# Reordering of the latent-square stage across the Scalar, Vector and Tensor engines, and of the first token-form conversion in the MLP

A Trainium2 kernel in raw Bass, reviewed for correctness before it was run.

## The reference

~~~python
import jax, jax.numpy as jnp
from jax import lax
import numpy as np
D_MODEL = 1024
BATCH = 1
SEQ = 512
DEPTH = 1
A_HEADS = 8
A_HEAD_DIM = 64
A_WIDTH = A_HEADS * A_HEAD_DIM
Q_LORA_RANK = 256
IDX_HEADS = 4
IDX_DIM = 64
TOPK_MAX = 256
Q_BLOCK = 128
B_WIDTH = 512
B_EXPAND = 128
B_HEADS = B_WIDTH // B_EXPAND
B_HEAD_V = B_WIDTH // B_HEADS
CHUNK = 16
D_FF = 4 * D_MODEL
EPS = 1e-6
COL_SIZES = (Q_LORA_RANK, A_WIDTH, A_WIDTH, IDX_DIM, IDX_HEADS,
             B_WIDTH, B_WIDTH, B_WIDTH, B_WIDTH, D_MODEL, D_MODEL)
D_IN = sum(COL_SIZES)
kernel_name = 'hybrid_dsa_hgrn2_gated_block'
def rms_norm(x, g):
    xf = x.astype(jnp.float32)
    y = xf * lax.rsqrt(jnp.mean(xf * xf, axis=-1, keepdims=True) + EPS)
    return (y * g.astype(jnp.float32)).astype(x.dtype)
def split_cols(t, sizes):
    points, acc = [], 0
    for s in sizes[:-1]:
        acc += s
        points.append(acc)
    return jnp.split(t, points, axis=-1)
def dsa_attention(q, k, v, q_idx, k_idx, w_idx):
    B, L = q.shape[0], q.shape[1]
    topk = min(TOPK_MAX, L // 4)
    nblk = L // Q_BLOCK
    key_pos = jnp.arange(L)
    scale = A_HEAD_DIM ** -0.5
    idx_scale = (IDX_DIM ** -0.5) * (IDX_HEADS ** -0.5)
    k_idx_f = k_idx.astype(jnp.float32)
    def to_blocks(t):
        return t.reshape((B, nblk, Q_BLOCK) + t.shape[2:]).swapaxes(0, 1)
    def block(args):
        qb, qib, wb, start = args
        q_pos = start + jnp.arange(Q_BLOCK)
        causal = key_pos[None, :] <= q_pos[:, None]
        rel = jax.nn.relu(jnp.einsum('bthd,bsd->bths', qib.astype(jnp.float32), k_idx_f))
        score = jnp.einsum('bth,bths->bts', wb.astype(jnp.float32) * idx_scale, rel)
        score = jnp.where(causal[None], score, -jnp.inf)
        top_val, top_idx = lax.top_k(score, topk)
        valid = top_val > -jnp.inf
        kg = jax.vmap(lambda kb, ib: kb[ib])(k, top_idx)
        vg = jax.vmap(lambda vb, ib: vb[ib])(v, top_idx)
        logits = jnp.einsum('bthd,btkhd->bhtk', qb.astype(jnp.float32), kg.astype(jnp.float32)) * scale
        logits = jnp.where(valid[:, None], logits, -jnp.inf)
        p = jax.nn.softmax(logits, axis=-1)
        o = jnp.einsum('bhtk,btkhd->bthd', p, vg.astype(jnp.float32))
        return o.astype(q.dtype)
    starts = jnp.arange(nblk) * Q_BLOCK
    out = lax.map(block, (to_blocks(q), to_blocks(q_idx), to_blocks(w_idx), starts))
    return out.swapaxes(0, 1).reshape(B, L, A_WIDTH)
def hgrn2_chunkwise(q, f_logit, i, lb):
    B, L, H, dk = q.shape
    dv = i.shape[-1]
    n = L // CHUNK
    lbh = lb.reshape(H, dk).astype(jnp.float32)
    f = lbh + (1.0 - lbh) * jax.nn.sigmoid(f_logit.astype(jnp.float32))
    k = 1.0 - f
    log_f = jnp.log(f)
    def chunks(t):
        return t.reshape(B, n, CHUNK, H, t.shape[-1])
    qc, kc, vc, gc = chunks(q.astype(jnp.float32)), chunks(k), chunks(i.astype(jnp.float32)), chunks(log_f)
    b = jnp.cumsum(gc, axis=2)
    b_end = b[:, :, -1]
    causal = jnp.tril(jnp.ones((CHUNK, CHUNK), dtype=bool))
    diff = b[:, :, :, None] - b[:, :, None, :]
    decay = jnp.exp(jnp.where(causal[None, None, :, :, None, None], diff, -jnp.inf))
    attn = jnp.einsum('bnthd,bnshd,bntshd->bnhts', qc, kc, decay)
    o_intra = jnp.einsum('bnhts,bnshv->bnthv', attn, vc)
    kv = jnp.einsum('bnshd,bnshv->bnhdv', kc * jnp.exp(b_end[:, :, None] - b), vc)
    def step(S, inp):
        dec, upd = inp
        return dec[..., None] * S + upd, S
    S0 = jnp.zeros((B, H, dk, dv), jnp.float32)
    _, S_prev = lax.scan(step, S0, (jnp.exp(b_end).swapaxes(0, 1), kv.swapaxes(0, 1)))
    S_prev = S_prev.swapaxes(0, 1)
    o_inter = jnp.einsum('bnthd,bnhdv->bnthv', qc * jnp.exp(b), S_prev)
    return (o_intra + o_inter).reshape(B, L, H, dv)
def setup_inputs(seed: int = 0) -> dict:
    key = jax.random.key(seed)
    ks = jax.random.split(key, 24)
    f32 = jnp.float32
    def nrm(k, shape, fan_in):
        return jax.random.normal(k, shape, f32) * (fan_in ** -0.5)
    def gain(k, shape):
        return 1.0 + 0.05 * jax.random.normal(k, shape, f32)
    def bias(k, shape, s=0.01):
        return s * jax.random.normal(k, shape, f32)
    return {
        'x': jax.random.normal(ks[0], (BATCH, SEQ, D_MODEL), f32),
        'c': jax.random.normal(ks[1], (BATCH, D_MODEL), f32),
        'w_ada': nrm(ks[2], (DEPTH, D_MODEL, 6 * D_MODEL), D_MODEL),
        'b_ada': bias(ks[3], (DEPTH, 6 * D_MODEL), 0.02),
        'norm1_g': gain(ks[4], (DEPTH, D_MODEL)),
        'w_in': nrm(ks[5], (DEPTH, D_MODEL, D_IN), D_MODEL),
        'q_lat_norm_g': gain(ks[6], (DEPTH, Q_LORA_RANK)),
        'w_uq': nrm(ks[7], (DEPTH, Q_LORA_RANK, A_WIDTH), Q_LORA_RANK),
        'w_uq_idx': nrm(ks[8], (DEPTH, Q_LORA_RANK, IDX_HEADS * IDX_DIM), Q_LORA_RANK),
        'q_norm_g': gain(ks[9], (DEPTH, A_HEAD_DIM)),
        'k_norm_g': gain(ks[10], (DEPTH, A_HEAD_DIM)),
        'k_idx_norm_g': gain(ks[11], (DEPTH, IDX_DIM)),
        'hgrn_lb': 0.5 * jax.random.normal(ks[12], (DEPTH + 1, B_WIDTH), f32),
        'hgrn_o_norm_g': gain(ks[13], (DEPTH, B_WIDTH)),
        'w_proj_a': nrm(ks[14], (DEPTH, A_WIDTH, D_MODEL), A_WIDTH),
        'w_proj_b': nrm(ks[15], (DEPTH, B_WIDTH, D_MODEL), B_WIDTH),
        'w_out': nrm(ks[16], (DEPTH, D_MODEL, D_MODEL), D_MODEL),
        'norm2_g': gain(ks[17], (DEPTH, D_MODEL)),
        'w_mlp1': nrm(ks[18], (DEPTH, D_MODEL, D_FF), D_MODEL),
        'b_mlp1': bias(ks[19], (DEPTH, D_FF)),
        'w_mlp2': nrm(ks[20], (DEPTH, D_FF, D_MODEL), D_FF),
        'b_mlp2': bias(ks[21], (DEPTH, D_MODEL)),
    }
def reference(x, c, w_ada, b_ada, norm1_g, w_in, q_lat_norm_g, w_uq, w_uq_idx, q_norm_g, k_norm_g,
              k_idx_norm_g, hgrn_lb, hgrn_o_norm_g, w_proj_a, w_proj_b, w_out, norm2_g,
              w_mlp1, b_mlp1, w_mlp2, b_mlp2):
    B, L = x.shape[0], x.shape[1]
    lb_all = jnp.cumsum(jax.nn.softmax(hgrn_lb.astype(jnp.float32), axis=0), axis=0)
    c_act = jax.nn.silu(c)
    for l in range(DEPTH):
        mod = c_act @ w_ada[l] + b_ada[l]
        shift1, scale1, gate1, shift2, scale2, gate2 = jnp.split(mod, 6, axis=-1)
        h = rms_norm(x, norm1_g[l]) * (1.0 + scale1[:, None]) + shift1[:, None]
        proj = h @ w_in[l]
        (q_lat, a_k, a_v, k_idx, w_idx, b_q, b_f, b_i, b_g, gate_a, gate_b) = split_cols(proj, COL_SIZES)
        q_lat = rms_norm(q_lat, q_lat_norm_g[l])
        a_q = rms_norm((q_lat @ w_uq[l]).reshape(B, L, A_HEADS, A_HEAD_DIM), q_norm_g[l])
        a_k = rms_norm(a_k.reshape(B, L, A_HEADS, A_HEAD_DIM), k_norm_g[l])
        a_v = a_v.reshape(B, L, A_HEADS, A_HEAD_DIM)
        q_idx = (q_lat @ w_uq_idx[l]).reshape(B, L, IDX_HEADS, IDX_DIM)
        k_idx = rms_norm(k_idx, k_idx_norm_g[l])
        out_a = dsa_attention(a_q, a_k, a_v, q_idx, k_idx, w_idx)
        hq = jax.nn.silu(b_q).reshape(B, L, B_HEADS, B_EXPAND)
        hf = b_f.reshape(B, L, B_HEADS, B_EXPAND)
        hi = b_i.reshape(B, L, B_HEADS, B_HEAD_V)
        o_b = hgrn2_chunkwise(hq, hf, hi, lb_all[l]).astype(x.dtype)
        o_b = rms_norm(o_b, hgrn_o_norm_g[l].reshape(B_HEADS, B_HEAD_V)).reshape(B, L, B_WIDTH)
        out_b = o_b * jax.nn.silu(b_g)
        merged = jax.nn.sigmoid(gate_a) * (out_a @ w_proj_a[l]) + jax.nn.sigmoid(gate_b) * (out_b @ w_proj_b[l])
        x = x + gate1[:, None] * (merged @ w_out[l])
        h2 = rms_norm(x, norm2_g[l]) * (1.0 + scale2[:, None]) + shift2[:, None]
        y = jnp.square(jax.nn.relu(h2 @ w_mlp1[l] + b_mlp1[l])) @ w_mlp2[l] + b_mlp2[l]
        x = x + gate2[:, None] * y
    return x
_drawn_inputs = setup_inputs
def setup_inputs(seed=0):
    import zlib
    import numpy as np
    out = dict(_drawn_inputs(seed))
    spreads = {}
    factors = {'norm1_g': 3.087,
     'q_lat_norm_g': 7.025,
     'q_norm_g': 8.0,
     'k_norm_g': 8.0,
     'k_idx_norm_g': 7.707,
     'hgrn_lb': 5.504,
     'hgrn_o_norm_g': 4.594,
     'b_mlp1': 25.038,
     'b_mlp2': 199.248,
     'norm2_g': 4.742}
    for name, (base, spread) in spreads.items():
        noise = np.random.default_rng([zlib.crc32(name.encode()), seed]).standard_normal(out[name].shape)
        drawn = base * np.exp(spread * noise) if base else spread * noise
        out[name] = __import__('jax').numpy.asarray(drawn.astype(out[name].dtype))
    for name, factor in factors.items():
        out[name] = (out[name] * factor).astype(out[name].dtype)
    return out
~~~

## The kernel before

This version passed the check below.

Parts that the change does not touch are left out, as marked.

~~~python
from contextlib import ExitStack
import concourse.bass as bass
from concourse import mybir
F32 = mybir.dt.float32
F32R = mybir.dt.float32r
I8 = mybir.dt.int8
ALU = mybir.AluOpType
ACT = mybir.ActivationFunctionType
AXES = mybir.AxisListType
P = 128
WS = 4
EPS = 1e-6
MASKED = -3.0e38
TAKEN = -3.4028235e38
TAKEN_BELOW = -3.3e38
FORBID = -1.0e30
KC, TB, RC, AC, BH, IH, MH = 8, 4, 2, 4, 4, 4, 16
T, D, R, AW, HD, BW = 512, 1024, 256, 512, 64, 512
AH = AW // HD
TOPK = min(256, T // 4)
NA = 7
NR = 8
assert (KC * P, TB * P, RC * P, AC * P, BH * P, 2 * HD, TOPK) == (D, T, R, AW, BW, P, P)
V_G1, V_G2, V_QG = 8, 16, 24
V_B1 = 26
V_B2 = V_B1 + 2 * MH
V_BADA = V_B2 + KC
V_LB = V_BADA + 6 * KC
V_OG = V_LB + 2 * BH
V_HQ = V_OG + BH
V_HK = V_HQ + 1
V_KIG = V_HK + 1
N_COL = V_KIG + 8
U_UQI, U_V, U_UQ, U_B = 8, 9, 13, 14
U_M = U_B + 16
U_P = U_M + 2 * KC
U_O = U_P + KC
U_1 = [U_O + KC, U_O + KC + 2 * MH]
U_2 = [u + MH for u in U_1]
N_UNITS = U_2[1] + MH
def hybrid_block(nc, xt, c, cols, ada_t, w_units, out):
# ... lines 42 to 44 left out
    G = [0]
    for g in groups:
        G.append(G[-1] + g)
    E_O = G[U_P]
    E_1 = [E_O + KC, E_O + 2 * KC + MH]
    E_2 = [e + MH for e in E_1]
    T_U = 3 * KC
    xt_v = xt.rearrange("(j k p) t -> j p k t", p=P, k=2)
    out_v = out.rearrange("(m p) t -> m p t", p=P)
    with ExitStack() as ctx:
        base = -(-nc.sbuf_base // 32) * 32
        KB = 1024
# ... lines 57 to 66 left out
        RB = 96 * KB
# ... lines 68 to 73 left out
        RA = 128 * KB
# ... lines 75 to 85 left out
        RL = 168 * KB
        XR = 207 * KB
        kw = place("kw", RL, [P, T])
        lat_hi = place("lat_hi", RL + 4 * KB, [P, RC, T], F32R)
        lat_lo = place("lat_lo", RL + 8 * KB, [P, RC, T], F32R)
        kiT = place("kiT", RL + 12 * KB, [P, T])
        qiT = place("qiT", RL + 16 * KB, [P, RC, T])
        sq = place("sq", RL + 20 * KB, [P, 2, T])
        h_full = place("h_full", RL + 24 * KB, [P, 2, T])
        kw_sq = place("kw_sq", RL + 24 * KB, [P, T])
# ... lines 96 to 124 left out
        HF = T // 2
# ... lines 126 to 145 left out
        RC_ = 200 * KB
# ... lines 147 to 149 left out
        causal = place("causal", RC_ + 1536, [P, P])
        col = place("col", RC_ + 2048, [P, N_COL])
        mod = place("mod", RC_ + 3072, [P, 6 * KC])
        sc = place("sc", RC_ + 3072 + 192, [P, 64])
        wi_nat = place("wi_nat", RC_ + 3072 + 448, [P, TB, IH])
        top8 = place("top8", RC_ + 3072 + 512, [P, 3, 8])
        smx = place("smx", RC_ + 3072 + 608, [P, 3, AH, TB])
        lvl_mask = place("lvl_mask", RC_ + 3072 + 992, [P, 7, P], I8)
        A1, LBC, OML, XRS, LRS, KRS, LEPS = (sc[:, 0:8], sc[:, 8:12], sc[:, 12:16], sc[:, 16:20], sc[:, 20:24],
                                             sc[:, 24:28], sc[:, 28:32])
        GQK = sc[:, 32:33]
        EPSC = sc[:, 33:34]
        LBD = sc[:, 34:38]
        A2 = sc[:, 40:48]
        ORS = sc[:, 56:60]
        GB2 = sc[:, 48:56]
        KIG = col[0:HD, V_KIG:V_KIG + 1]
        SHIFT1, SCALE1, GATE1, SHIFT2, SCALE2, GATE2 = (mod[:, 8 * i:8 * i + 8] for i in range(6))
        bank = [ctx.enter_context(nc.psum_tensor(f"bank{i}", [P, T], F32)) for i in range(8)]
        def sem(name):
            return ctx.enter_context(nc.semaphore(name))
        c_loaded, col_loaded = sem("c_loaded"), sem("col_loaded")
        c_spread, cs_ready, cact_ready = sem("c_spread"), sem("cs_ready"), sem("cact_ready")
        x_loaded = [sem(f"x_loaded{i}") for i in range(KC // 2)]
        ada_loaded = [sem(f"ada_loaded{i}") for i in range(NR)]
        ada_used = sem("ada_used")
        ada2_loaded, ada2_used = [sem("ada2_loaded_even"), sem("ada2_loaded_odd")], sem("ada2_used")
        w_loaded = [sem(f"w_loaded{i}") for i in range(WS)]
        hi_ready, lo_ready = sem("hi_ready"), sem("lo_ready")
        ones_ready, consts_ready, consts_step = sem("ones_ready"), sem("consts_ready"), sem("consts_step")
        dve_own, act_own = sem("dve_own"), sem("act_own")
        lb_ready, gqk_ready = sem("lb_ready"), sem("gqk_ready")
        xsq_ready, xsq_added, xsq_summed, xroot_ready, xspread = (
            sem("xsq_ready"), sem("xsq_added"), sem("xsq_summed"), sem("xroot_ready"), sem("xspread"))
        a1_ready, xn_ready, hfull_ready = sem("a1_ready"), sem("xn_ready"), sem("hfull_ready")
        slice_done, a_done = sem("slice_done"), sem("a_done")
        lat_ready, latsq_ready, latsq_added = sem("lat_ready"), sem("latsq_ready"), sem("latsq_added")
        kw_ready, kwsq_ready, k_taken = sem("kw_ready"), sem("kwsq_ready"), sem("k_taken")
        ki_summed, ki_root, ki_spread, ki_ready = (sem("ki_summed"), sem("ki_root"), sem("ki_spread"),
                                                   sem("ki_ready"))
        lat_summed, lat_root = sem("lat_summed"), sem("lat_root")
        qi_done, qi_taken, v_unit, v_ready = sem("qi_done"), sem("qi_taken"), sem("v_unit"), sem("v_ready")
        qsq_ready, qsq_summed, q_rooted, q_ready = (sem("qsq_ready"), sem("qsq_summed"), sem("q_rooted"),
                                                    sem("q_ready"))
        sq_ready, sq_summed, rt_ready, rt_used = (sem("sq_ready"), sem("sq_summed"), sem("rt_ready"),
                                                  sem("rt_used"))
        mod_ready = sem("mod_ready")
        t_ready, t_hi, t_lo = sem("t_ready"), sem("t_hi"), sem("t_lo")
        group_done, lin_evac = sem("group_done"), sem("lin_evac")
        wi_turned, wi_ready = sem("wi_turned"), sem("wi_ready")
        score_done, rel_ready, rel_used = sem("score_done"), sem("rel_ready"), sem("rel_used")
        i_done = sem("i_done")
        hg_sig, f_ready, k_ready, e_ready, silu_ready = (sem("hg_sig"), sem("f_ready"), sem("k_ready"),
                                                         sem("e_ready"), sem("silu_ready"))
        lvl_ready, lvl_done, lvl_taken = sem("lvl_ready"), sem("lvl_done"), sem("lvl_taken")
        ks_ready, ks_turned, kn_ready, kv_done, s_ready, o_done = (
            sem("ks_ready"), sem("ks_turned"), sem("kn_ready"), sem("kv_done"), sem("s_ready"),
            sem("o_done"))
        on_ready, o_turned = sem("on_ready"), sem("o_turned")
        osq_ready, osq_summed, ort_ready, o_ready, obhi_ready, ob_ready = (
            sem("osq_ready"), sem("osq_summed"), sem("ort_ready"), sem("o_ready"), sem("obhi_ready"),
            sem("ob_ready"))
        logit_done, logit_masked, exp_done, prob_ready = (
            sem("logit_done"), sem("logit_masked"), sem("exp_done"), sem("prob_ready"))
        prob_turned, probT_ready, pv_done, oahi_ready, oa_ready = (
            sem("prob_turned"), sem("probT_ready"), sem("pv_done"), sem("oahi_ready"), sem("oa_ready"))
        sqo_ready, sqo_added, orow_summed, orow_ready, orow_spread = (
            sem("sqo_ready"), sem("sqo_added"), sem("orow_summed"), sem("orow_ready"), sem("orow_spread"))
        proj_taken = sem("proj_taken")
        out_half, half_evac = sem("out_half"), sem("half_evac")
        sigb_ready = sem("sigb_ready")
        sum_ready, mh_ready, merged_ready = sem("sum_ready"), sem("mh_ready"), sem("merged_ready")
# ... lines 222 to 230 left out
        OFF_Q = [P * b * (b + 1) // 2 for b in range(TB)]
        OFF_K = [0, 512, 896, 1152]
        PAIRS = AH // 2
        SCORE_BANK = [7, 0, 1, 2]
        V_BANK = 3
        Q_BANK = [0, 1, 7, 2]
        ADA_PAIR = [0, 0, 3, 6, 8]
        U_F = U_B + 2 * BH
# ... lines 239 to 250 left out
        LOGIT_BANK = [[6, 4, 2, 3], [6, 7, 4, 5]]
        I_BANK = [G[U_F] % 2, 1 - G[U_F] % 2, 4, 5]
        assert G[U_F + BH] % 2 == G[U_F] % 2
        PROJ_BANK = [4, 6, 2]
        OUT_BANK = [0, 1, 0, 1, 0, 1, 4, 5]
        HALF = [slice(0, T // 2), slice(T // 2, T)]
        M_H = KC - 3
        W_12, W_22, W_11, W_S1, W_S3, W_S2, W_S4 = range(7)
        W_21 = 3
        NQ = 2 * KC
        RING = [2, 3]
# ... lines 262 to 265 left out
        def in_place(h, n):
            return n == 0 or h == 1 and n >= 2
        def form_sums(h, n, k):
            if in_place(h, n):
# ... lines 270 to 285 left out
        def _(sp):
            for j in range(KC // 2):
                sp.dma_start(xT[:, 2 * j:2 * j + 2], xt_v[j]).then_inc(x_loaded[j], 16)
            def load(n, slot, width=8):
                if not isinstance(n, int) or n >= WS:
                    sp.wait_ge(lo_ready, n - WS + 1)
                src = w_units[n] if isinstance(n, int) else w_units[ds(n, 1)].rearrange("o p n -> p (o n)")
# ... lines 293 to 351 left out
        def _(pool):
# ... lines 353 to 369 left out
            for l in range(7):
                H = 1 << l
# ... lines 372 to 374 left out
                for cm, b0, st in ((1, 0, -2 * H), (-1, H - 1, 2 * H)):
                    last = nc.gpsimd.affine_select(out=second, in_=second, compare_op=ALU.is_ge, fill=0.0,
                                                   base=b0, pattern=[[st, nb], [0, H]],
                                                   channel_multiplier=cm)
                    if l < 6 or cm > 0:
                        step(last)
            last.then_inc(consts_ready, 1)
# ... lines 382 to 417 left out
        def _(act):
# ... lines 419 to 423 left out
            act.dma_start(c_row[0:1, :], c).then_inc(c_loaded, 16)
            act.dma_start(col[:], cols).then_inc(col_loaded, 16)
            def split_hi(n, s=None, width=8):
                if s is None:
# ... lines 428 to 430 left out
            def x_square(k):
                act.wait_ge(x_loaded[k // 2], 16)
                nc.scalar.activation(x_sq[:, k], xT[:, k], ACT.Square).then_inc(xsq_ready, 1)
            def c_sigmoid(j):
                act.wait_ge(c_spread, j + 1)
# ... lines 436 to 438 left out
            x_square(0)
            x_square(1)
            c_sigmoid(0)
            x_square(2)
            x_square(3)
            c_sigmoid(1)
            x_square(4)
            x_square(6)
            x_square(7)
            nc.scalar.activation(warm[:, 2:4], ident[:, 2:4], ACT.Sqrt)
            act.wait_ge(xsq_summed, KC // 2)
            nc.scalar.activation(XRS, bank[7][:, 0:T:P], ACT.Sqrt, scale=1.0 / D, bias=EPSC
                                 ).then_inc(xroot_ready, 1)
            split_hi(0, width=NA)
            for k in range(KC):
                act.wait_ge(xn_ready, k + 1)
                act.wait_ge(a1_ready, k + 1)
                nc.scalar.activation(h_hi[:, k], tmp[:, k % 2], ACT.Identity, scale=A1[:, k:k + 1],
                                     bias=SHIFT1[:, k:k + 1]).then_inc(t_hi, 1)
                if k >= 2:
                    act.wait_ge(t_lo, k - 1)
                nc.scalar.activation(h_full[:, k % 2], tmp[:, k % 2], ACT.Identity, scale=A1[:, k:k + 1],
                                     bias=SHIFT1[:, k:k + 1]).then_inc(hfull_ready, 1)
                if k + 1 < KC:
                    if k + 1 >= WS:
                        act.wait_ge(slice_done, k + 1 - WS + 1)
                    split_hi(k + 1, width=NA)
            act.wait_ge(slice_done, 5)
            split_hi(U_UQI, width=4)
            act.wait_ge(slice_done, 6)
            split_hi(U_V)
            for k in range(RC):
                act.wait_ge(a_done, k + 1)
                nc.scalar.activation(lat_hi[:, k], bank[k][:], ACT.Identity,
                                     scale=col[:, V_QG + k:V_QG + k + 1])
                nc.scalar.activation(sq[:, k], bank[k][:], ACT.Square).then_inc(latsq_ready, 1)
            act.wait_ge(a_done, 3)
            nc.scalar.activation(kw[0:HD + IH, :], bank[2][0:HD + IH, :], ACT.Copy).then_inc(kw_ready, 1)
            act.wait_ge(t_lo, KC)
            nc.scalar.activation(kw_sq[0:HD, :], bank[2][0:HD, :], ACT.Square).then_inc(kwsq_ready, 1)
            act.wait_ge(slice_done, 7)
            split_hi(U_V + 1)
            for j in range(AC):
                act.wait_ge(a_done, 4 + j)
                nc.scalar.activation(kT[:, j], bank[V_BANK + j][:], ACT.Copy).then_inc(k_taken, 1)
            act.wait_ge(ki_summed, 1)
            nc.scalar.activation(KRS, bank[2][:, 0:TB], ACT.Sqrt, scale=1.0 / HD, bias=EPSC
                                 ).then_inc(ki_root, 1)
            split_hi(U_V + 2)
            for m in range(2):
                act.wait_ge(qi_done, m + 1)
                nc.scalar.activation(qiT[:, m], bank[SCORE_BANK[m]][:], ACT.Copy).then_inc(qi_taken, 1)
            act.wait_ge(lb_ready, 1)
            act.wait_ge(lat_summed, 1)
            nc.scalar.activation(LRS, bank[1][:, 0:TB], ACT.Sqrt, scale=1.0 / R, bias=EPSC
                                 ).then_inc(lat_root, 1)
            split_hi(U_V + 3)
            nc.scalar.activation(LBC, LBC, ACT.Exp)
            nc.scalar.activation(OML, OML, ACT.Exp).then_inc(lb_ready, 1)
            nsq = [0]
            def square(src, buf=sq):
                s = nsq[0]
                nsq[0] += 1
                if s >= 2:
                    act.wait_ge(sq_summed, s - 1)
                nc.scalar.activation(buf[:, s % 2], src, ACT.Square).then_inc(sq_ready, 1)
            def root(j, s_last, dst, width):
                act.wait_ge(sq_summed, s_last + 1)
                nc.scalar.activation(dst, bank[6 + j % 2][:], ACT.Sqrt, scale=1.0 / width,
                                     bias=EPSC).then_inc(rt_ready, 1)
            def take(g, dst):
                act.wait_ge(group_done, g + 1)
                nc.scalar.activation(q_sq[:, g], bank[Q_BANK[g]][:], ACT.Square).then_inc(qsq_ready, 1)
                nc.scalar.activation(dst, bank[Q_BANK[g]][:], ACT.Copy).then_inc(lin_evac, 1)
            nrel = [0]
            def relus(qb):
                n = (qb + 1) * P
                for h in range(IH):
# ... lines 517 to 521 left out
                    nc.scalar.activation(rel[:, s % 2, 0:n], bank[SCORE_BANK[h]][:, 0:n], ACT.Relu,
                                         scale=HD ** -0.5 * IH ** -0.5).then_inc(rel_ready, 1)
            act.wait_ge(v_unit, 1)
            split_hi(U_UQ)
# ... lines 526 to 550 left out
            def hg_keys(h):
                act.wait_ge(f_ready, h + 1)
                nc.scalar.activation(hg("k", h), hg("f", h), ACT.Identity, scale=-1.0,
                                     bias=1.0).then_inc(k_ready, 1)
            def fill_out(i):
# ... lines 556 to 581 left out
            def o_square(h):
                act.wait_ge(o_done, h + 1)
                if h:
                    act.wait_ge(o_turned, h)
                nc.scalar.activation(osq[:], bank[5][:], ACT.Square).then_inc(osq_ready, 1)
            def o_root(h):
                act.wait_ge(osq_summed, h + 1)
                nc.scalar.activation(ORS, ORS, ACT.Sqrt, scale=1.0 / P, bias=EPSC).then_inc(ort_ready, 1)
            def head_out(h):
                act.wait_ge(o_ready, h + 1)
# ... lines 592 to 651 left out
            for p in range(PAIRS + 1):
# ... lines 653 to 658 left out
                if p < PAIRS:
                    for t, qb, e in heads(p):
                        act.wait_ge(logit_masked, 8 * p + t + 1)
                        w = pr[:, e, OFF_Q[qb]:OFF_Q[qb] + (qb + 1) * P]
                        nc.scalar.activation(w, w, ACT.Exp, scale=-1.0, bias=smx[:, 1, 2 * p + e, qb:qb + 1],
                                             accum_out=smx[:, 2, 2 * p + e, qb:qb + 1]).then_inc(exp_done, 1)
                    gate(KC + 2 * p + 1, sig_b[:, 2 * p + 1])
# ... lines 666 to 681 left out
            for m in range(M_H):
                act.wait_ge(lin_evac, E_O + m + 1)
                if m >= 2:
                    act.wait_ge(sqo_added, max(1, m - 2))
                nc.scalar.activation(sq_o[:, m % 2], xT[:, m], ACT.Square).then_inc(sqo_ready, 1)
                split_hi(U_O + m + WS)
            def half_square(m, x):
# ... lines 689 to 693 left out
                act.wait_ge(sqo_added, M_H - 2 + i + (2 if x and i == 2 else 0))
                nc.scalar.activation(sq_o[:, m % 2, t], xT[:, m, t], ACT.Square).then_inc(sqo_ready, 1)
            def half_root(x):
                act.wait_ge(orow_summed, x + 1)
                b = slice(2 * x, 2 * x + 2)
                nc.scalar.activation(ORS[:, b], bank[7][:, b], ACT.Sqrt, scale=1.0 / D,
                                     bias=EPSC).then_inc(orow_ready, 1)
            def half_hi(x, k):
# ... lines 702 to 725 left out
            def up_relu(h, j):
# ... lines 727 to 730 left out
                nc.scalar.activation(relu_u[:, j % 2], up_bank(h, j)[:], ACT.Relu,
                                     bias=col[:, V_B1 + MH * h + j:V_B1 + MH * h + j + 1]).then_inc(lin_evac, 1)
            def up_square(h, j):
                w = T if j % 2 else HF
                act.wait_ge(lin_evac, E_1[h] + j + 1)
                nc.scalar.activation(u_hi[:, j, 0:w], relu_u[:, j % 2, 0:w], ACT.Square).then_inc(u_hi_ready, 1)
            def tforms_hi(h, i):
                act.wait_ge(tform_ready, 4 * (KC * h + i + 1))
                for _, hi, _, raw in tx[h][i]:
                    nc.scalar.activation(hi[:], raw[:], ACT.Copy)
                nc.scalar.activation(u_hi[:, 2 * i, HF:T], t1_raw[:, 2 * i, HF:T], ACT.Copy).then_inc(tform_hi, 1)
            def blocks_hi(h, n):
                form_slot_free(act, h, n)
                act.wait_ge(*raw_loaded(h, n))
                nc.scalar.activation(wf_hi[n % RING[h]][:, W_12:W_11 + 1], raw_forms(h, n)[:, W_12:W_11 + 1],
                                     ACT.Copy).then_inc(wform_hi, 1)
            def sums_hi(h, n):
                hi = wf_hi[n % RING[h]]
                act.wait_ge(wform_ready, 2 * (NQ * h + n + 1))
                if n == 1:
                    nc.scalar.activation(hi[:, W_S1:W_S2], wf_a[:], ACT.Copy)
                    nc.scalar.activation(hi[:, W_S2:W_S4 + 1], wf_b[:], ACT.Copy).then_inc(wform_hi, 1)
                else:
                    sums = wf_raw[n % RING[h]][:, W_S1:W_S4 + 1] if in_place(h, n) else wf_s[:]
                    nc.scalar.activation(hi[:, W_S1:W_S4 + 1], sums, ACT.Copy).then_inc(wform_hi, 1)
            def first_part(h, q):
                act.wait_ge(bank_done, 3 * (4 * h + q) + 1)
                act.wait_ge(lin_evac, E_2[h] + max(0, 2 * q - 1))
                nc.scalar.activation(part[:, 0, 0], part_bank(h, q, 0)[:, 0:HF], ACT.Copy).then_inc(p1_ready, 1)
            def out_bias(m):
                act.wait_ge(gb_ready, 1)
                nc.scalar.activation(xT[:, m], xT[:, m], ACT.Identity, bias=GB2[:, m:m + 1]).then_inc(bias_ready, 1)
            for h in range(2):
                if h:
                    act.wait_ge(quad_done, NQ - 1)
                    split_hi(U_1[1])
                    split_hi(U_1[1] + 1)
                    first_part(0, KC // 2 - 1)
                    act.wait_ge(quad_done, NQ)
                    split_hi(U_1[1] + 2)
                    split_hi(U_1[1] + 3)
                for j in range(MH - 2):
                    up_relu(h, j)
                    up_square(h, j)
                    if j < MH - WS:
                        split_hi(U_1[h] + WS + j)
                    if h == 0 and j >= KC:
                        out_bias(j - KC)
                    if j % 2 and j < MH - 3:
                        tforms_hi(h, j // 2)
                blocks_hi(h, 0)
                tforms_hi(h, KC - 2)
                sums_hi(h, 0)
                up_relu(h, MH - 2)
                up_square(h, MH - 2)
                if h == 0:
                    out_bias(KC - 2)
                blocks_hi(h, 1)
                sums_hi(h, 1)
                up_relu(h, MH - 1)
                if h:
                    blocks_hi(h, 2)
                up_square(h, MH - 1)
                if h:
                    sums_hi(h, 2)
                    blocks_hi(h, 3)
                    sums_hi(h, 3)
                    tforms_hi(h, KC - 1)
                else:
                    blocks_hi(h, 2)
                    sums_hi(h, 2)
                    tforms_hi(h, KC - 1)
                    out_bias(KC - 1)
                for n in range(4 if h else 3, NQ):
                    if n >= 3 + RING[h] and (n - 3 - RING[h]) % 4 == 0:
                        first_part(h, (n - 3 - RING[h]) // 4)
                    blocks_hi(h, n)
                    sums_hi(h, n)
            first_part(1, KC // 2 - 1)
            act.wait_ge(lin_evac, E_2[1] + KC - 1)
            act.dma_start(out_v[KC - 1][:, T // 2:T], xT[:, KC - 1, T // 2:T]).then_inc(tail_written, 16)
            act.wait_ge(tail_written, 16)
        @block.vector
        def _(dve):
# ... lines 815 to 820 left out
            dve.wait_ge(col_loaded, 16)
            step(v.tensor_tensor(LBD, col[:, V_LB:V_LB + BH], col[:, V_LB + BH:V_LB + 2 * BH], ALU.max))
            v.tensor_tensor(LBC, col[:, V_LB:V_LB + BH], LBD, ALU.subtract)
            v.tensor_tensor(OML, col[:, V_LB + BH:V_LB + 2 * BH], LBD, ALU.subtract).then_inc(lb_ready, 1)
            v.tensor_tensor(GQK, col[:, V_HQ:V_HQ + 1], col[:, V_HK:V_HK + 1], ALU.mult).then_inc(gqk_ready, 1)
            def x_add(p):
                dve.wait_ge(xsq_ready, [2, 4, 5, 7][p])
# ... lines 828 to 841 left out
            def ada_dot1(i):
                f = i // 2 + (0 if i % 2 else KC)
                dve.wait_ge(ada_loaded[i % NR], 16 * (i // NR + 1))
                if i >= 2:
                    dve.wait_ge(ada_used, i - 1)
                v.tensor_tensor_reduce(out=ada_drop[:, i % 2], in0=ada_raw[:, i % NR], in1=c_act[:], scale=1.0,
                                       scalar=col[:, V_BADA + f:V_BADA + f + 1], op0=ALU.mult, op1=ALU.add,
                                       accum_out=mod[:, f:f + 1]).then_inc(ada_used, 1)
            def split_part(n, width):
                dve.wait_ge(hi_ready, n + 1)
                v.tensor_tensor(w_lo[:, n % WS, 0:width], w_raw[:, n % WS, 0:width],
                                w_hi[:, n % WS, 0:width].bitcast(F32), ALU.subtract).then_inc(lo_ready, 1)
            def gain1(k):
                dve.wait_ge(ada_used, 2 * k + 2)
                v.scalar_tensor_tensor(out=A1[:, k:k + 1], in0=SCALE1[:, k:k + 1], scalar=1.0,
                                       in1=col[:, V_G1 + k:V_G1 + k + 1], op0=ALU.add, op1=ALU.mult
                                       ).then_inc(a1_ready, 1)
            ada_dot1(0)
            dve.wait_ge(xroot_ready, 1)
            v.reciprocal(XRS, XRS).then_inc(xroot_ready, 1)
            ada_dot1(1)
            dve.wait_ge(xspread, 1)
            for k in range(KC):
                v.tensor_tensor(tmp[:, k % 2], xT[:, k], bank[7][:], ALU.mult).then_inc(xn_ready, 1)
                gain1(k)
                split_part(k, NA)
                if k + 1 < KC:
                    ada_dot1(2 * k + 2)
                dve.wait_ge(hfull_ready, k + 1)
                v.tensor_tensor(h_lo[:, k], h_full[:, k % 2], h_hi[:, k].bitcast(F32), ALU.subtract
                                ).then_inc(t_lo, 1)
                if k + 1 < KC:
                    ada_dot1(2 * k + 3)
                else:
                    split_part(U_UQI, 4)
            for k in range(RC):
                dve.wait_ge(latsq_ready, k + 1)
                v.scalar_tensor_tensor(out=lat_lo[:, k], in0=bank[k][:], scalar=col[:, V_QG + k:V_QG + k + 1],
                                       in1=lat_hi[:, k].bitcast(F32), op0=ALU.mult, op1=ALU.subtract
                                       ).then_inc(lat_ready, 1)
            dve.wait_ge(t_lo, KC)
            v.tensor_tensor(lat_sq[:], sq[:, 0], sq[:, 1], ALU.add).then_inc(latsq_added, 1)
            dve.wait_ge(ki_root, 1)
            v.reciprocal(KRS, KRS).then_inc(ki_root, 1)
            dve.wait_ge(ki_spread, 1)
            dve.wait_ge(kw_ready, 1)
            for r in (0, HD):
                v.scalar_tensor_tensor(out=kiT[r:r + HD, :], in0=kw[0:HD, :], scalar=KIG, in1=bank[2][0:HD, :],
                                       op0=ALU.mult, op1=ALU.mult).then_inc(ki_ready, 1)
            dve.wait_ge(lat_root, 1)
            v.scalar_tensor_tensor(out=LEPS, in0=LRS, scalar=EPS, in1=LRS, op0=ALU.mult, op1=ALU.mult)
            step(v.reciprocal(LRS, LRS))
            dve.wait_ge(wi_turned, 1)
            v.tensor_tensor(wi_nat[:], bank[1][:, 8:8 + TB * IH].rearrange("p (b h) -> p b h", b=TB),
                            LRS.unsqueeze(2).to_broadcast([P, TB, IH]), ALU.mult).then_inc(wi_ready, 1)
            def split_lo(n):
                dve.wait_ge(hi_ready, n + 1 - (MH if n >= U_2[0] else 0))
                v.tensor_tensor(w_lo[:, n % WS], w_raw[:, n % WS], w_hi[:, n % WS].bitcast(F32),
                                ALU.subtract).then_inc(lo_ready, 1)
            def scaled(x, k):
                s = KC * x + k
                if s >= 2:
                    dve.wait_ge(t_lo, KC + s - 1)
                t = HALF[x]
                v.scalar_tensor_tensor(out=tmp[:, s % 2, 0:T // 2], in0=xT[:, k, t], scalar=A2[:, k:k + 1],
                                       in1=bank[6 - x][:, t], op0=ALU.mult, op1=ALU.mult).then_inc(t_ready, 1)
            def lows(x, k):
                s = KC * x + k
                t = HALF[x]
                dve.wait_ge(t_hi, KC + s + 1)
                v.scalar_tensor_tensor(out=h_lo[:, k, t], in0=tmp[:, s % 2, 0:T // 2], scalar=SHIFT2[:, k:k + 1],
                                       in1=h_hi[:, k, t].bitcast(F32), op0=ALU.add, op1=ALU.subtract
                                       ).then_inc(t_lo, 1)
            def head_norm(j, dst, g, rr):
                dve.wait_ge(rt_ready, j - 6)
                step(v.reciprocal(rr, rr))
# ... lines 918 to 996 left out
            def head_out(h):
                dve.wait_ge(o_turned, h + 1)
                dve.wait_ge(silu_ready, h + 1)
                g = hg_g[:] if h == BH - 1 else bT[:, 3 * BH + h]
                v.scalar_tensor_tensor(out=hg_t[:], in0=bank[7][:], scalar=col[:, V_OG + h:V_OG + h + 1],
                                       in1=g, op0=ALU.mult, op1=ALU.mult).then_inc(o_ready, 1)
            def head_out_lo(h):
# ... lines 1004 to 1020 left out
            def taken(l, h):
# ... lines 1022 to 1029 left out
                else:
# ... lines 1031 to 1034 left out
                    else:
                        H = 1 << l
# ... lines 1037 to 1042 left out
            for h in range(BH):
                dve.wait_ge(k_ready, h + 1)
                dve.wait_ge(e_ready, h + 1)
                for l in range(7):
                    H = 1 << l
                    if l >= 2 or h:
                        dve.wait_ge(lvl_done, 8 * h + l - 2 * (l == 1))
                    v.tensor_tensor(hg_qk[:, l % 2].rearrange("p (b two h) -> p b two h", two=2, h=H),
# ... lines 1051 to 1094 left out
            def ada_add(i):
# ... lines 1096 to 1098 left out
                if i:
                    dve.wait_ge(ada2_used, i)
                v.tensor_tensor_reduce(out=ada_drop2[:], in0=src[:], in1=c_act[:], scale=1.0,
                                       scalar=col[:, V_BADA + f:V_BADA + f + 1], op0=ALU.mult, op1=ALU.add,
                                       accum_out=mod[:, f:f + 1]).then_inc(ada2_used, 1)
            def oa_low(j):
# ... lines 1105 to 1108 left out
            for p in range(PAIRS + 1):
# ... lines 1110 to 1114 left out
                if p < PAIRS:
# ... lines 1116 to 1120 left out
                    for t, qb, e in heads(p):
# ... lines 1122 to 1124 left out
                        v.tensor_tensor_reduce(
                            out=pr[:, e, OFF_Q[qb]:OFF_Q[qb] + n], in0=bank[LOGIT_BANK[p > 0][t % 4]][:, 0:n],
                            in1=score[:, qb, 0:n], scale=q_root[:, qb, 2 * p + e:2 * p + e + 1], scalar=-TAKEN, op0=ALU.add, op1=ALU.min,
                            accum_out=smx[:, 1, 2 * p + e, qb:qb + 1]).then_inc(logit_masked, 1)
                    for t, qb, e in heads(p):
# ... lines 1130 to 1169 left out
            dve.wait_ge(ada2_used, 3 * KC)
            v.scalar_tensor_tensor(out=A2, in0=SCALE2, scalar=1.0, in1=col[:, V_G2:V_G2 + KC],
                                   op0=ALU.add, op1=ALU.mult).then_inc(mod_ready, 1)
            def half_out(m, x):
# ... lines 1174 to 1300 left out
            for h in range(2):
# ... lines 1302 to 1308 left out
                for j in range(MH - 2):
# ... lines 1310 to 1318 left out
                    if h == 0 and j == KC - 1:
                        dve.wait_ge(ada2_used, 4 * KC)
                        v.tensor_tensor(GB2, GATE2, col[:, V_B2:V_B2 + KC], ALU.mult).then_inc(gb_ready, 1)
                sums(h, 0)
                tforms_lo(h, KC - 2)
# ... lines 1324 to 1353 left out
        def _(pe):
# ... lines 1355 to 1391 left out
                             stop=p == KC // 2 - 1 and b == TB - 1)
                end.then_inc(xsq_summed, 1)
            idle_products(3)
            pe.wait_ge(xroot_ready, 2)
            row_spread(7, XRS).then_inc(xspread, 1)
            idle_products(5)
            def a_pass(w, k, h, units, first=False, last=False):
                for u in units:
                    end = mm(bank[u][:], w[:, k % WS, u], h[:, k], start=first, stop=last)
                return end
            pe.wait_ge(cact_ready, 2)
            for k in range(KC - 1):
                pe.wait_ge(hi_ready, k + 1)
                pe.wait_ge(t_hi, k + 1)
                a_pass(w_hi, k, h_hi, range(NA), first=k == 0)
                pe.wait_ge(lo_ready, k + 1)
                a_pass(w_lo, k, h_hi, range(NA))
                pe.wait_ge(t_lo, k + 1)
                a_pass(w_hi, k, h_lo, range(NA)).then_inc(slice_done, 1)
            k = KC - 1
            pe.wait_ge(hi_ready, k + 1)
            pe.wait_ge(t_hi, k + 1)
            a_pass(w_hi, k, h_hi, range(NA))
            pe.wait_ge(lo_ready, k + 1)
            pe.wait_ge(t_lo, k + 1)
            for u in range(NA):
                a_pass(w_lo, k, h_hi, (u,))
                a_pass(w_hi, k, h_lo, (u,), last=True).then_inc(a_done, 1)
            pe.wait_ge(kwsq_ready, 1)
            pe.wait_ge(kw_ready, 1)
            row_sums(2, 0, kw_sq, HD, True, True).then_inc(ki_summed, 1)
            pe.wait_ge(lo_ready, U_UQI + 1)
            pe.wait_ge(lat_ready, RC)
            for m in range(2):
                b = SCORE_BANK[m]
                for i, j in enumerate((m, 2 + m)):
                    mm(bank[b][:], w_hi[:, U_UQI % WS, j], lat_hi[:, i], start=i == 0, stop=False)
                    mm(bank[b][:], w_hi[:, U_UQI % WS, j], lat_lo[:, i], start=False, stop=False)
                    end = mm(bank[b][:], w_lo[:, U_UQI % WS, j], lat_hi[:, i], start=False, stop=i == 1)
                end.then_inc(qi_done, 1)
            pe.wait_ge(ki_root, 2)
            row_spread(2, KRS).then_inc(ki_spread, 1)
            pe.wait_ge(latsq_added, 1)
            for b in range(TB):
                end = nc.tensor.transpose(bank[1][:, 8 + b * IH:8 + (b + 1) * IH],
                                          kw[HD:HD + IH, b * P:(b + 1) * P], ident[HD:HD + IH, HD:HD + IH])
            end.then_inc(wi_turned, 1)
            row_sums(1, 0, lat_sq, P, True, True).then_inc(lat_summed, 1)
            ns = [0]
            def sum_square(j, first, last, ones_, buf=sq):
                s = ns[0]
                ns[0] += 1
                pe.wait_ge(sq_ready, s + 1)
                if first and j >= 9:
                    pe.wait_ge(rt_ready, j - 8)
                mm(bank[6 + j % 2][:], ones_[:], buf[:, s % 2], start=first, stop=last
                   ).then_inc(sq_summed, 1)
            def sum_squares(j, n, ones_):
                for i in range(n):
                    sum_square(j, i == 0, i == n - 1, ones_)
            nscore = [0]
            def scores(qb):
                n = (qb + 1) * P
                for h in range(IH):
                    r = HD * (h % 2)
                    s = nscore[0]
                    nscore[0] += 1
                    if s >= IH:
                        pe.wait_ge(rel_ready, s - IH + 1)
# ... lines 1461 to 1492 left out
            for m in range(AC):
                product(U_UQ % WS, Q_BANK[m], h_rhs(lat_hi), h_rhs(lat_lo), [4 * k + m for k in range(RC)])
            def b_unit(j):
                n = U_B + j
# ... lines 1497 to 1564 left out
            def level(l, h):
                if l < 0:
                    pe.wait_ge(k_ready, h + 1)
                else:
                    pe.wait_ge(lvl_ready, 7 * h + l + 1)
                if l <= 4 and (h or l >= 1):
                    pe.wait_ge(lvl_taken, 6 * h + l)
                out, d = bank[2 + (min(l, 4) + 1) % 2], hg_qk[:, l % 2]
                for b in range(TB):
# ... lines 1574 to 1581 left out
                    else:
                        H = 1 << l
# ... lines 1584 to 1837 left out
            def quads(h, n, kinds=range(7)):
# ... lines 1839 to 1851 left out
                for x in kinds:
                    form, t = ((W_11, 0), (W_S2, 5), (W_S3, 4), (W_S1, 1), (W_12, 2), (W_S4, 3), (W_22, 6))[x]
                    dst = part_bank(h, q, x // 2)[:, HALF[x % 2]]
                    for e in range(2):
                        i = 2 * g + e
                        w = slice(e * P, (e + 1) * P)
                        f, l = g == 0 and e == 0 and x % 2 == 0, g == 3 and e == 1 and (x % 2 == 1 or x == 6)
                        mm(dst, hi[:, form, w], token_form(t, 0, i), start=f, stop=False)
                        mm(dst, hi[:, form, w], token_form(t, 1, i), start=False, stop=False)
# ... lines 1861 to 1881 left out
def kernel(**inputs):
# ... lines 1883 to 1914 left out
    cols = np.zeros((P, N_COL), np.float32)
    for first, name in ((V_G1, "norm1_g"), (V_G2, "norm2_g"), (V_QG, "q_lat_norm_g"), (V_B1, "b_mlp1"),
                        (V_B2, "b_mlp2"), (V_BADA, "b_ada"), (V_LB, "hgrn_lb"), (V_OG, "hgrn_o_norm_g")):
        w = a[name].reshape(-1, P).T
        cols[:, first:first + w.shape[1]] = w
    for first, name in ((V_HQ, "q_norm_g"), (V_HK, "k_norm_g"), (V_KIG, "k_idx_norm_g")):
        cols[:, first] = np.tile(a[name].reshape(-1), 2)
# ... lines 1922 to 1924 left out
    args = [nc.dram_tensor(name, v.shape, F32, kind="ExternalInput").ap() for name, v in arrays.items()]
    out = nc.dram_tensor("out", (D, T), F32, kind="ExternalOutput").ap()
# ... lines 1927 to 1930 left out
~~~

## The change

The change lets the Vector engine form the low half of the query latent as soon as the high half is written, signalled by a new semaphore `lathi_ready`, instead of after the Scalar engine's square. The squares move behind the `kw` copy and `kw_sq`, and each waits for the Vector engine to finish with its bank, so the chain to the index key starts earlier. The Tensor engine gains a wait on `latsq_ready` for index-query products whose output bank still feeds a square. In the MLP the first `tforms_hi` of half 0 moves behind the third `up_relu`, so the Scalar engine does not stall on it at once.

~~~diff
--- before.py
+++ after.py
@@ -183,8 +183,9 @@
             sem("xsq_ready"), sem("xsq_added"), sem("xsq_summed"), sem("xroot_ready"), sem("xspread"))
         a1_ready, xn_ready, hfull_ready = sem("a1_ready"), sem("xn_ready"), sem("hfull_ready")
         slice_done, a_done = sem("slice_done"), sem("a_done")
         lat_ready, latsq_ready, latsq_added = sem("lat_ready"), sem("latsq_ready"), sem("latsq_added")
+        lathi_ready = sem("lathi_ready")
         kw_ready, kwsq_ready, k_taken = sem("kw_ready"), sem("kwsq_ready"), sem("k_taken")
         ki_summed, ki_root, ki_spread, ki_ready = (sem("ki_summed"), sem("ki_root"), sem("ki_spread"),
                                                    sem("ki_ready"))
         lat_summed, lat_root = sem("lat_summed"), sem("lat_root")
@@ -469,14 +470,16 @@
             split_hi(U_V)
             for k in range(RC):
                 act.wait_ge(a_done, k + 1)
                 nc.scalar.activation(lat_hi[:, k], bank[k][:], ACT.Identity,
-                                     scale=col[:, V_QG + k:V_QG + k + 1])
-                nc.scalar.activation(sq[:, k], bank[k][:], ACT.Square).then_inc(latsq_ready, 1)
+                                     scale=col[:, V_QG + k:V_QG + k + 1]).then_inc(lathi_ready, 1)
             act.wait_ge(a_done, 3)
             nc.scalar.activation(kw[0:HD + IH, :], bank[2][0:HD + IH, :], ACT.Copy).then_inc(kw_ready, 1)
             act.wait_ge(t_lo, KC)
             nc.scalar.activation(kw_sq[0:HD, :], bank[2][0:HD, :], ACT.Square).then_inc(kwsq_ready, 1)
+            for k in range(RC):
+                act.wait_ge(lat_ready, k + 1)
+                nc.scalar.activation(sq[:, k], bank[k][:], ACT.Square).then_inc(latsq_ready, 1)
             act.wait_ge(slice_done, 7)
             split_hi(U_V + 1)
             for j in range(AC):
                 act.wait_ge(a_done, 4 + j)
@@ -770,14 +773,16 @@
                     split_hi(U_1[1] + 2)
                     split_hi(U_1[1] + 3)
                 for j in range(MH - 2):
                     up_relu(h, j)
+                    if h == 0 and j == 2:
+                        tforms_hi(0, 0)
                     up_square(h, j)
                     if j < MH - WS:
                         split_hi(U_1[h] + WS + j)
                     if h == 0 and j >= KC:
                         out_bias(j - KC)
-                    if j % 2 and j < MH - 3:
+                    if j % 2 and j < MH - 3 and (h or j > 1):
                         tforms_hi(h, j // 2)
                 blocks_hi(h, 0)
                 tforms_hi(h, KC - 2)
                 sums_hi(h, 0)
@@ -874,13 +879,14 @@
                     ada_dot1(2 * k + 3)
                 else:
                     split_part(U_UQI, 4)
             for k in range(RC):
-                dve.wait_ge(latsq_ready, k + 1)
+                dve.wait_ge(lathi_ready, k + 1)
                 v.scalar_tensor_tensor(out=lat_lo[:, k], in0=bank[k][:], scalar=col[:, V_QG + k:V_QG + k + 1],
                                        in1=lat_hi[:, k].bitcast(F32), op0=ALU.mult, op1=ALU.subtract
                                        ).then_inc(lat_ready, 1)
             dve.wait_ge(t_lo, KC)
+            dve.wait_ge(latsq_ready, RC)
             v.tensor_tensor(lat_sq[:], sq[:, 0], sq[:, 1], ALU.add).then_inc(latsq_added, 1)
             dve.wait_ge(ki_root, 1)
             v.reciprocal(KRS, KRS).then_inc(ki_root, 1)
             dve.wait_ge(ki_spread, 1)
@@ -1422,8 +1428,10 @@
             row_sums(2, 0, kw_sq, HD, True, True).then_inc(ki_summed, 1)
             pe.wait_ge(lo_ready, U_UQI + 1)
             pe.wait_ge(lat_ready, RC)
             for m in range(2):
+                if b < RC:
+                    pe.wait_ge(latsq_ready, b + 1)
                 b = SCORE_BANK[m]
                 for i, j in enumerate((m, 2 + m)):
                     mm(bank[b][:], w_hi[:, U_UQI % WS, j], lat_hi[:, i], start=i == 0, stop=False)
                     mm(bank[b][:], w_hi[:, U_UQI % WS, j], lat_lo[:, i], start=False, stop=False)
~~~

## The check

The check is the build for the chip, then a run in the instruction-level simulator with its race detector on. The run must end, and the outputs must be finite and agree with the reference within bounds. The ways it can end:

A. it passes
B. a data race: two accesses to the same memory (SBUF, PSUM or DRAM) that nothing orders, a PSUM bank conflict among them
C. a semaphore race: a wait that different increments can meet, or an increment or clear that is not ordered with a wait and can change what the wait sees
D. deadlock or hang: instructions wait on each other for ever, whether the build finds the cycle, the simulator stops, or the run times out
E. NaN or inf turns up in an output or on the way
F. wrong values: finite, but they differ from the reference by more than the check allows
G. a read of memory that was never written or still holds another tile's data, or an access out of bounds
H. the build refuses the kernel: no space, an operand or instruction that the hardware rules do not allow, or a check of the builder such as low-precision accumulation
I. the chip stops the program with an error

## The review, before the run

**Banks 0 and 1 in the latent stage (highest risk).** `bank[0]` and `bank[1]` hold the latent sums. They are read by the ACT copy to `lat_hi`, by the DVE `scalar_tensor_tensor` into `lat_lo`, and by the ACT `Square` into `sq[:, k]`.

Before the change, DVE waited for `latsq_ready` before `lat_lo`. `pe.wait_ge(lat_ready, RC)` therefore implied that both squares were done. Now DVE waits only for `lathi_ready`, and the square comes after `act.wait_ge(lat_ready, k + 1)`. `lat_ready` at 2 no longer says anything about the squares, so PE needs a wait of its own before it overwrites either bank.

**The added PE wait.** It reads `if b < RC: pe.wait_ge(latsq_ready, b + 1)`, and it stands above `b = SCORE_BANK[m]`. It therefore tests the previous value of `b`, with `SCORE_BANK = [7, 0, 1, 2]`:
- Trip m=0: `b` is left from the x-square sum loop, whose last line tests `b == TB - 1`. That loop runs directly in the PE body, so `b` is 3. 3 < 2 is false and no wait is emitted; `b` becomes 7.
- Trip m=1: the test sees 7. No wait is emitted; `b` becomes 0, and `mm(bank[0], ..., start=True)` is issued.

The guard never fires, although m=1 is the trip that needs it. Python raises no error, because `b` is already bound.

**Does anything else order ACT's `Square` of `bank[0]` before that matmul?** PE has waited for `kwsq_ready` 1, `kw_ready` 1, `lo_ready` 9 and `lat_ready` 2. On ACT, `kw` and `kw_sq` both precede the squares. `lat_ready` comes from DVE instructions that the squares themselves wait for, and `lo_ready` 9 is an earlier DVE split. None follows the square.

PE's six matmuls into bank 7 may often let the square finish first, but that is timing and not order. A PE write and an ACT read of one whole bank are left unordered. The Trainium skill's PSUM page asks for such accesses to be guarded by semaphore per bank and quadrant. In an overlap the square would also read index-query partials.

**Bank 1.** PE writes it only after `pe.wait_ge(latsq_added, 1)`. DVE raises that after `dve.wait_ge(latsq_ready, RC)`, so this is safe.

**ACT against DVE on banks 0 and 1.** DVE reads bank k after `lathi_ready` k+1, and the square waits for `lat_ready` k+1. The two reads cannot collide.

**`lat_hi` and `sq`.** `lat_hi` reaches DVE through `lathi_ready` and reaches PE transitively through `lat_ready`. `lat_sq` reads `sq` only after `latsq_ready` reaches 2. Both are safe.

**Counts.** `lathi_ready`, `lat_ready` and `latsq_ready` each get two increments from one engine, and no wait exceeds 2.

**Deadlock in the latent chain.** ACT writes both `lat_hi` slices without needing DVE's `lat_lo` work. DVE writes both `lat_lo` slices, then ACT squares, then DVE adds. `kw_sq` needs `t_lo` 8, which DVE raises before the `lat_lo` work. There is no cycle.

**`tforms_hi(0, 0)`.** It still runs exactly once: the old site is suppressed by `(h or j > 1)`, and the new one is at j=2. `tform_hi` counts and their order are unchanged. `up_relu(0, 2)` now precedes it. Its hidden waits could in principle depend on a DVE step behind `tforms_lo(0, 0)`, but its weights are split ahead and its `relu_u` slot belongs to j=0. A small deadlock risk remains.

**Build and numerics.** One more semaphore is allocated; shapes, dtypes and arithmetic are unchanged.

**Least trusted place:** the `if b < RC` guard placed before `b` is assigned.

Chances: A 4%, B 89%, C 1%, D 2%, E 0.5%, F 2%, G 0.5%, H 1%, I 0%.

Forecast: B

## The result

The version failed with a data race.

~~~text
PsumBankConflict: PSUM bank conflict (core 0): PE WRITE(bank0) and the earlier Activation READ(bank0) both use PSUM bank 0, partitions 0-31, and nothing orders them: the earlier instruction is Activation instruction #45 and engine PE is only synchronized with Activation instructions through #44. Two engines may not access one 2048-byte PSUM bank within the same 32-partition quadrant at the same time, reads included and whether or not their bytes overlap (here partitions 0-127 on Activation and 0-127 on PE): the bank is one single-ported RAM per partition and the hardware does not arbitrate. On trn2 the NEFF runs to completion and NRT reports TRAINIUM_NC_ERROR_TYPE_PSUM_COLLISION (NRT_EXEC_COMPLETED_WITH_ERR, code 1004), a colliding read can return corrupted data and a colliding Activation or DVE write is mostly dropped; measured for every pairing of a PE write, an Activation read or write and a DVE read or write in one block, clean across quadrants and across banks. Order the two with a semaphore wait, or put them on different banks. (neuron-cc's scheduler fences such pairs, in a pass concourse does not run; Tile serializes the accesses to each PSUM bank.)
Prior Instruction I-864 : ACT Activation wait:S[lat_ready]>=1 out=[dt.float32@sq_77_set:[[1024, 128], [1, 512]]] in=[dt.float32@bank0_set:[[512, 128], [1, 512]], 0, 1, 0] func=ActivationFunctionType.Square  update:S[latsq_ready]++1
Current Instruction I-4334 :  PE Matmult out=[dt.float32@bank0_set:[[512, 128], [1, 512]]] in=[dt.float32r@lat_hi_73_set:[[1024, 128], [1, 512]], dt.float32r@w_hi_50_set+128:[[4096, 128], [1, 128]]] start_tensor_calc=True stop_tensor_calc=False tile_size=(128, 128) tile_position=(0, 0) 
~~~

## The repair

A later version passed the same check. Against the failing version:

~~~diff
--- before.py
+++ after.py
@@ -1423,21 +1423,21 @@
             for u in range(NA):
                 a_pass(w_lo, k, h_hi, (u,))
                 a_pass(w_hi, k, h_lo, (u,), last=True).then_inc(a_done, 1)
             pe.wait_ge(kwsq_ready, 1)
             pe.wait_ge(kw_ready, 1)
             row_sums(2, 0, kw_sq, HD, True, True).then_inc(ki_summed, 1)
             pe.wait_ge(lo_ready, U_UQI + 1)
             pe.wait_ge(lat_ready, RC)
             for m in range(2):
+                b = SCORE_BANK[m]
                 if b < RC:
                     pe.wait_ge(latsq_ready, b + 1)
-                b = SCORE_BANK[m]
                 for i, j in enumerate((m, 2 + m)):
                     mm(bank[b][:], w_hi[:, U_UQI % WS, j], lat_hi[:, i], start=i == 0, stop=False)
                     mm(bank[b][:], w_hi[:, U_UQI % WS, j], lat_lo[:, i], start=False, stop=False)
                     end = mm(bank[b][:], w_lo[:, U_UQI % WS, j], lat_hi[:, i], start=False, stop=i == 1)
                 end.then_inc(qi_done, 1)
             pe.wait_ge(ki_root, 2)
             row_spread(2, KRS).then_inc(ki_spread, 1)
             pe.wait_ge(latsq_added, 1)
             for b in range(TB):
~~~

## Why

**The fault.** In the PE block the new guard reads `b` before the line in which the loop sets it:

`if b < RC:` / `pe.wait_ge(latsq_ready, b + 1)` / `b = SCORE_BANK[m]`

`SCORE_BANK` is `[7, 0, 1, 2]`, so the loop writes bank 7 at m=0 and bank 0 at m=1. Only m=1 needs the wait. There the guard tests the 7 left from m=0; 7 < 2 is false, and no wait is emitted. Then `b` becomes 0 and the first matmul into bank 0 follows with no wait on the square before it.

At m=0 the guard tests whatever an earlier loop left in `b`. The review derives 3 from the x-square loop that ends on `b == TB - 1`. The run agrees to this extent: had `b` been 0 or 1 there, PE would have waited for `latsq_ready` at 1 or 2, and the bank 0 write would have been ordered after the first square.

**Why the wait had become necessary.** In the version before, DVE waited for `latsq_ready` at k+1 before each `lat_lo`. PE's `pe.wait_ge(lat_ready, RC)` therefore implied both squares. The change makes DVE wait for `lathi_ready` and places `Square` after `act.wait_ge(lat_ready, k + 1)`. The square is now a sibling of PE's product behind `lat_ready`, and that semaphore no longer covers it.

**How the message comes about.** The prior instruction is the ACT `Square` on bank 0 with `wait:S[lat_ready]>=1`, which is k=0. The current one is a PE matmul into bank 0 with weights at `w_hi_50_set+128`. `U_UQI % WS` is 8 % 4 = 0, so offset 128 is column block j=1. That is m=1, i=0, with `start_tensor_calc=True`. PE is synchronized with ACT through #44 and the square is #45. In code order the ACT instruction just before that square is `kw_sq`, whose `kwsq_ready` PE does wait for. PE thus knows that ACT reached `kw_sq` and nothing later.

**The repair.** It moves `b = SCORE_BANK[m]` above the guard. At m=0 `b` is 7 and no wait is needed, since neither latent square reads bank 7. At m=1 `b` is 0 and PE waits for `latsq_ready` at 1, which the k=0 square raises on completion. The read of bank 0 is then finished before PE overwrites it. This is a real ordering, so it cures the fault and does not merely silence the check. Bank 1 needed nothing: PE writes it after `latsq_added`, which DVE raises after `latsq_ready` reaches 2.

The wait adds no cycle. The k=0 square follows `kw_sq` on ACT, which PE has already waited for through `kwsq_ready`; beyond that it needs only `lat_ready` at 1, and PE has already passed `lat_ready` at 2.

**What has nothing to do with it.** The `tforms_hi(0, 0)` move, the new semaphore's counts and the DVE wait `dve.wait_ge(latsq_ready, RC)` are untouched by the repair, and the repaired version passes with them.

**Not settled.** The message proves missing order. It does not show that the two accesses overlapped in time or that any output was wrong in this run.

## On a chip

Yes, if the two meet in time: the Trainium skill's PSUM page reports a TensorE write against a ScalarE read of one bank and quadrant as a hardware collision, with status 1004 and mostly wrong data for the reader. Even without a collision, a late square would read index-query partials instead of the latent, and by the code its sum feeds `LRS` and `wi_nat`. Whether the timing on a chip would bring them together is not shown.

## The review in hindsight

The forecast was right in letter and place. The deciding step was asking what `lat_ready` still implied after the squares moved behind it, and then evaluating the replacement guard with the value `b` holds on each trip, not the one its author would expect: "The guard never fires, although m=1 is the trip that needs it."

Going on to list the semaphores PE waits for just before the index-query products, and showing that none follows the square, argued against accidental cover. The tool's "only synchronized with Activation instructions through #44" says the same.

The value 3 at m=0 was inferred from the final test of a loop that is only partly printed. It mattered to the forecast: had the value been 0 or 1, a wait would have been emitted at m=0 and would have ordered the bank 0 write at m=1 as well.

The remark that a small deadlock risk remained at `tforms_hi(0, 0)` was left open; the repaired version passes with that move in place.

## What to carry to other kernels

When a change moves a read behind the semaphore that used to cover it, a later writer of that buffer may have lost an implied ordering. For each such writer, check that it still waits for something that follows the moved read, directly or through another engine, as bank 1 does here through `latsq_added`. Check that the replacement wait is really emitted: work out its Python condition with the value the variable holds at that line on each trip, since a name left bound by an earlier loop raises no error. For PSUM, count reads as well as writes, by bank and quadrant.
